# Two-layer trunk: biased attention with S5 scan, then forget-gated attention

A Trainium2 kernel in Tile, and a series of changes to it. Each change is traced through the code, then its result is given.

The kernel runs an even layer (biased attention beside an S5 scan, both gated) and an odd layer (attention with cumulative forget biases), then a final norm. `project` multiplies activations by weights, each split into high and low F32R parts. `next_w` streams the weights through four `wr` slots and three `wh`/`wl` slots, and sums build up in three `ps_acc` banks. ScalarE and VectorE evacuate PSUM, GpSimd does masks and some elementwise work, and the SP queue carries most loads and stores. SBUF pools are opened and closed in a stack on two sides, and Tile derives the semaphores and slot waits from the tile accesses.

## The inputs

The reference program's inputs, by name, type and shape:

~~~text
x: float32 [1, 256, 2048]
norm_even_g: float32 [1, 2048]
w_in_even: float32 [1, 2048, 6144]
rel_bias: float32 [1, 16, 257]
s5_lambda_re: float32 [1, 64, 64]
s5_lambda_im: float32 [1, 64, 64]
s5_log_dt: float32 [1, 64]
s5_b_re: float32 [1, 64, 64, 16]
s5_b_im: float32 [1, 64, 64, 16]
s5_c_re: float32 [1, 64, 16, 64]
s5_c_im: float32 [1, 64, 16, 64]
s5_d: float32 [1, 64, 16]
w_glu: float32 [1, 1024, 1024]
b_glu: float32 [1, 1024]
w_out_even: float32 [1, 2048, 2048]
norm_odd_g: float32 [1, 2048]
w_in_odd: float32 [1, 2048, 8208]
b_forget: float32 [1, 16]
w_out_odd: float32 [1, 2048, 2048]
final_norm_g: float32 [2048]
~~~

## The kernel

This version passes the check below.

~~~python
import math
from contextlib import ExitStack
import concourse.bass as bass
import concourse.tile as tile
from concourse import mybir
from concourse._compat import with_exitstack
from concourse.masks import make_identity
F32 = mybir.dt.float32
F32R = mybir.dt.float32r
AF = mybir.ActivationFunctionType
ALU = mybir.AluOpType
AX = mybir.AxisListType
PSUM = bass.MemoryType.PSUM
DRAM = bass.MemoryType.DRAM
P = 128
L = 256
D = 2048
NT = 512
CK = 2
EPS = 1e-6
NEG = -1.0e30
LOWEST = -3.0e38
AH, AD = 16, 64
CH, CD = 16, 128
G, GC, PS5 = 64, 16, 64
TC, NCH = 8, 32
NGQ = 16
TWO_PI_1 = 6.28125
TWO_PI_2 = 0.0019340515136719
TWO_PI_3 = 2.0 * math.pi - TWO_PI_1 - TWO_PI_2
LN2_1 = 0.693359375
LN2_2 = math.log(2.0) - LN2_1
MAGIC = 12582912.0
PI_F = 3.1415925
@with_exitstack
def trunk(ctx: ExitStack, tc: tile.TileContext, a, out: bass.AP, dbg=None):
    nc = tc.nc
    dbg = dbg or {}
    const = ctx.enter_context(tc.tile_pool(name="const", bufs=1))
    wp = ctx.enter_context(tc.tile_pool(name="wp", bufs=3))
    actp = ctx.enter_context(tc.tile_pool(name="actp", bufs=1))
    dram = ctx.enter_context(tc.tile_pool(name="dram", bufs=1, space=DRAM))
    ps_acc = ctx.enter_context(tc.tile_pool(name="ps_acc", bufs=3, space=PSUM))
    ps_tr = ctx.enter_context(tc.tile_pool(name="ps_tr", bufs=3, space=PSUM))
    ps_sc = ctx.enter_context(tc.tile_pool(name="ps_sc", bufs=2, space=PSUM))
    warm = const.tile([P, 1], F32, name="warm")
    nc.vector.memset(warm, 0.0)
    nc.scalar.activation(warm, warm, AF.Exp)
    gE = const.tile([P, 16], F32, name="gE")
    nc.sync.dma_start(gE, a["gE"])
    xin = a["x"].rearrange("(t p) d -> p t d", p=P)
    ident = const.tile([P, P], F32, name="ident")
    make_identity(nc, ident)
    gO = const.tile([P, 16], F32, name="gO")
    nc.gpsimd.dma_start(gO, a["gO"])
    mhalf = const.tile([P, 2], F32, name="mhalf")
    nc.gpsimd.memset(mhalf, -0.5)
    def rstd_of(parts, name, n=2):
        ms, r, c = (const.tile([P, n], F32, name=f"{w}_{name}") for w in ("ms", "rs", "rc"))
        nc.vector.tensor_reduce(ms, parts, axis=AX.X, op=ALU.add)
        nc.vector.tensor_scalar(ms, ms, 1.0 / D, EPS, op0=ALU.mult, op1=ALU.add)
        nc.gpsimd.tensor_tensor(r, ms, mhalf[:, 0:n], op=ALU.pow)
        nc.vector.tensor_tensor(c, r, r, op=ALU.mult)
        nc.vector.tensor_tensor(c, c, ms, op=ALU.mult)
        nc.vector.tensor_scalar(c, c, -0.5, 1.5, op0=ALU.mult, op1=ALU.add)
        nc.vector.tensor_tensor(r, r, c, op=ALU.mult)
        return r
    def vexp(pool, dst, src, n, key):
        V = nc.vector
        xc, kf, r, p_ = (pool.tile([P, n], F32, name=f"ve{i}_{key}", tag=f"ve{i}", bufs=1) for i in range(4))
        ki = pool.tile([P, n], mybir.dt.int32, name=f"vei_{key}", tag="vei", bufs=1)
        V.tensor_scalar(xc, src, 89.0, -90.0, op0=ALU.min, op1=ALU.max)
        V.tensor_scalar(kf, xc, 1.0 / math.log(2.0), MAGIC, op0=ALU.mult, op1=ALU.add)
        V.tensor_scalar(kf, kf, MAGIC, -127.0, op0=ALU.subtract, op1=ALU.max)
        V.scalar_tensor_tensor(r, kf, -LN2_1, xc, op0=ALU.mult, op1=ALU.add)
        V.scalar_tensor_tensor(r, kf, -LN2_2, r, op0=ALU.mult, op1=ALU.add)
        V.tensor_scalar(kf, kf, 127.0, None, op0=ALU.add)
        V.tensor_copy(ki, kf)
        V.tensor_scalar(ki, ki, 23, None, op0=ALU.logical_shift_left)
        V.tensor_scalar(p_, r, 1.0 / 5040.0, None, op0=ALU.mult)
        for c in (1.0 / 720.0, 1.0 / 120.0, 1.0 / 24.0, 1.0 / 6.0, 0.5, 1.0):
            V.scalar_tensor_tensor(p_, p_, c, r, op0=ALU.add, op1=ALU.mult)
        V.scalar_tensor_tensor(dst, p_, 1.0, ki.bitcast(F32), op0=ALU.add, op1=ALU.mult)
    def split_T(src, c, g, dh, dl, name):
        for half in range(2):
            pt = ps_tr.tile([P, 2, L], F32, name=f"pt_{name}_{c}_{half}", tag="tr")
            for kk in range(2):
                kb = c * 4 + half * 2 + kk
                for t in range(2):
                    nc.tensor.transpose(pt[:, kk, t * P:(t + 1) * P],
                                        src[:, t, kb * P:(kb + 1) * P], ident)
            for kk in range(2):
                kb = c * 4 + half * 2 + kk
                nc.scalar.activation(dh[:, kb, :], pt[:, kk, :], AF.Copy, scale=g[:, kb:kb + 1])
                nc.vector.scalar_tensor_tensor(dl[:, kb, :], pt[:, kk, :], g[:, kb:kb + 1],
                                               dh[:, kb, :].bitcast(F32), op0=ALU.mult, op1=ALU.subtract)
    wpos = [0]
    def next_w(split=None, dst=None):
        i = wpos[0]
        wpos[0] += 1
        raw = wp.tile([P, CK * NT], F32, name=f"wr_{i}", tag="wr", bufs=4)
        if dst:
            wh, wl = dst
        else:
            wh = wp.tile([P, CK * NT], F32R, name=f"wh_{i}", tag="wh", bufs=3)
            wl = wp.tile([P, CK * NT], F32R, name=f"wl_{i}", tag="wl", bufs=3)
        step = NT if split else CK * NT
        for o in range(0, CK * NT, step):
            c = slice(o, o + step)
            nc.sync.dma_start(raw[:, c], a["w"][i][:, c])
            if split:
                split(o // NT)
            nc.scalar.activation(wh[:, c], raw[:, c], AF.Copy)
            nc.vector.tensor_tensor(wl[:, c], raw[:, c], wh[:, c].bitcast(F32), op=ALU.subtract)
        return wh, wl
    def project(ah, al, nkb, name, ready=None, by_token=False):
        acc = [ps_acc.tile([P, NT], F32, name=f"acc_{name}_{t}", tag="acc") for t in range(2)]
        def block(kb, wh, wl, t):
            c = slice(kb % CK * NT, (kb % CK + 1) * NT)
            sh, sl = ah[:, kb, t * P:(t + 1) * P], al[:, kb, t * P:(t + 1) * P]
            nc.tensor.matmul(acc[t], sh, wh[:, c], start=kb == 0, stop=False)
            nc.tensor.matmul(acc[t], sh, wl[:, c], start=False, stop=False)
            nc.tensor.matmul(acc[t], sl, wh[:, c], start=False, stop=kb == nkb - 1)
        if by_token:
            for t in range(2):
                for kb in range(nkb):
                    block(kb, *ready[kb // CK], t)
        else:
            for kc in range(nkb // CK):
                wh, wl = ready[kc] if ready else next_w()
                for kb in range(kc * CK, (kc + 1) * CK):
                    for t in range(2):
                        block(kb, wh, wl, t)
        return acc
    xTh = actp.tile([P, 16, L], F32R, name="xTh", tag="ah")
    xTl = actp.tile([P, 16, L], F32R, name="xTl", tag="al")
    l0 = ctx.enter_context(ExitStack())
    l0p = l0.enter_context(tc.tile_pool(name="l0p", bufs=1))
    s5bx, s5ax = ExitStack(), ExitStack()
    s5b = s5bx.enter_context(tc.tile_pool(name="s5b", bufs=1, side="right", reuse_waits="tile"))
    s5 = s5ax.enter_context(tc.tile_pool(name="s5", bufs=1, side="right", reuse_waits="tile"))
    xt = s5b.tile([P, 2, D], F32, name="xt", tag="X")
    xr = [s5b.tile([P, 8, L], F32, name=f"xTr_{c}", tag=t_) for c, t_ in enumerate(("un", "uT"))]
    pre = []
    def x_block(kb):
        src = xr[kb // 8][:, kb % 8, :]
        nc.scalar.activation(xTh[:, kb, :], src, AF.Copy, scale=gE[:, kb:kb + 1])
        nc.vector.scalar_tensor_tensor(xTl[:, kb, :], src, gE[:, kb:kb + 1],
                                       xTh[:, kb, :].bitcast(F32), op0=ALU.mult, op1=ALU.subtract)
    for k0, k1 in ((0, 2), (2, 4), (4, 8), (8, 12), (12, 16)):
        nc.sync.dma_start(xr[k0 // 8][:, k0 % 8:k0 % 8 + k1 - k0, :], a["xT"][:, k0:k1, :])
        if k0 == 0:
            pre.append(next_w(split=x_block))
            continue
        for kb in range(k0, k1):
            x_block(kb)
        pre.append(next_w())
        if k0 != 2:
            pre.append(next_w())
    for t in range(2):
        tc.keep_in_program_order(nc.sync.dma_start(xt[:, t, :], xin[:, t, :]))
    r0 = r0q = None
    def rms0(xt):
        parts = const.tile([P, 2, 1], F32, name="ssp0")
        for t in range(2):
            nc.scalar.activation(xt[:, t, :], xt[:, t, :], AF.Square, accum_out=parts[:, t, :])
        r = rstd_of(parts, "0")
        rq = const.tile([P, 2], F32, name="r0q")
        nc.vector.tensor_scalar(rq, r, 1.0 / math.sqrt(AD), None, op0=ALU.mult)
        return r, rq
    u_d = dram.tile([L, G * GC], F32, name="u_d")
    y_d = dram.tile([L, G * GC], F32, name="y_d")
    k_d = dram.tile([NGQ, P, 2 * TC * GC], F32, name="k_d")
    m_d = dram.tile([8, P, 8, TC * GC], F32, name="m_d")
    for n in range(2):
        if n == 0:
            r0, r0q = rms0(xt)
        acc = project(xTh, xTl, 16, f"u{n}", pre if n == 0 else None)
        for t in range(2):
            ut = s5b.tile([P, NT], F32, name=f"ut_{n}_{t}", tag="ut", bufs=2)
            nc.scalar.activation(ut, acc[t], AF.Copy, scale=r0[:, t:t + 1])
            nc.sync.dma_start(u_d[t * P:(t + 1) * P, n * NT:(n + 1) * NT], ut)
        if n == 0:
            def sm(name):
                return s5.tile([P, G], F32, name=name, tag="sm_" + name)
            lr, li, dt = sm("lr"), sm("li"), sm("dt")
            for h in range(2):
                nc.gpsimd.dma_start(lr[h * 64:(h + 1) * 64, :], a["s5lr"])
                nc.gpsimd.dma_start(li[h * 64:(h + 1) * 64, :], a["s5li"])
            nc.gpsimd.dma_start(dt, a["s5dt"].to_broadcast([P, G]))
            dcol = s5.tile([P, NGQ], F32, name="dcol")
            nc.gpsimd.dma_start(dcol, a["s5d"])
            sgn = s5.tile([P, 1], F32, name="sgn")
            nc.vector.memset(sgn[0:64, :], -1.0)
            nc.vector.memset(sgn[64:128, :], 1.0)
            nsgn = s5.tile([P, 1], F32, name="nsgn")
            nc.vector.memset(nsgn[0:64, :], 1.0)
            nc.vector.memset(nsgn[64:128, :], -1.0)
            ddiag = s5.tile([P, NGQ, GC], F32, name="ddiag")
            dmask = s5.tile([P, GC], F32, name="dmask")
            for g4 in range(4):
                nc.vector.tensor_copy(dmask[32 * g4:32 * g4 + 32, :],
                                      ident[32 * g4:32 * g4 + 32, 32 * g4:32 * g4 + GC])
            nc.vector.tensor_tensor(ddiag, dmask.unsqueeze(1).to_broadcast([P, NGQ, GC]),
                                    dcol.unsqueeze(2).to_broadcast([P, NGQ, GC]), op=ALU.mult)
            V = nc.vector
            mag, ang, kk_, ra, sn, cn, t0, t1 = (sm(n_) for n_ in ("mag", "ang", "kk", "ra", "sn", "cn", "t0", "t1"))
            vexp(s5, dt, dt, G, "dt")
            V.tensor_tensor(t0, lr, dt, op=ALU.mult)
            vexp(s5, mag, t0, G, "mag")
            V.tensor_tensor(ang, li, dt, op=ALU.mult)
            V.tensor_scalar(kk_, ang, 1.0 / (2.0 * math.pi), MAGIC, op0=ALU.mult, op1=ALU.add)
            V.tensor_scalar(kk_, kk_, MAGIC, None, op0=ALU.subtract)
            V.scalar_tensor_tensor(ra, kk_, -TWO_PI_1, ang, op0=ALU.mult, op1=ALU.add)
            V.scalar_tensor_tensor(ra, kk_, -TWO_PI_2, ra, op0=ALU.mult, op1=ALU.add)
            V.scalar_tensor_tensor(ra, kk_, -TWO_PI_3, ra, op0=ALU.mult, op1=ALU.add)
            V.tensor_scalar(ra, ra, PI_F, -PI_F, op0=ALU.min, op1=ALU.max)
            nc.scalar.activation(sn, ra, AF.Sin)
            V.tensor_scalar(t1, ra, -1.0, None, op0=ALU.mult)
            V.tensor_tensor(t1, t1, ra, op=ALU.max)
            V.tensor_scalar(t1, t1, -1.0, math.pi / 2, op0=ALU.mult, op1=ALU.add)
            nc.scalar.activation(cn, t1, AF.Sin)
            pr = s5.tile([P, 9, G], F32, name="pr")
            pi = s5.tile([P, 9, G], F32, name="pi")
            V.memset(pr[:, 0, :], 1.0)
            V.memset(pi[:, 0, :], 0.0)
            V.tensor_tensor(pr[:, 1, :], mag, cn, op=ALU.mult)
            V.tensor_tensor(pi[:, 1, :], mag, sn, op=ALU.mult)
            tp = s5.tile([P, 4, G], F32, name="tp")
            for lo_, cnt, mul in ((1, 1, 1), (1, 2, 2), (1, 4, 4)):
                dst = slice(mul + 1, mul + 1 + cnt)
                src = slice(lo_, lo_ + cnt)
                mr = pr[:, mul:mul + 1, :].to_broadcast([P, cnt, G])
                mi = pi[:, mul:mul + 1, :].to_broadcast([P, cnt, G])
                V.tensor_tensor(pr[:, dst, :], pr[:, src, :], mr, op=ALU.mult)
                V.tensor_tensor(tp[:, 0:cnt, :], pi[:, src, :], mi, op=ALU.mult)
                V.tensor_tensor(pr[:, dst, :], pr[:, dst, :], tp[:, 0:cnt, :], op=ALU.subtract)
                V.tensor_tensor(pi[:, dst, :], pi[:, src, :], mr, op=ALU.mult)
                V.tensor_tensor(tp[:, 0:cnt, :], pr[:, src, :], mi, op=ALU.mult)
                V.tensor_tensor(pi[:, dst, :], pi[:, dst, :], tp[:, 0:cnt, :], op=ALU.add)
            psg = s5.tile([P, 9, G], F32, name="psg")
            V.tensor_scalar(psg, pi, sgn, None, op0=ALU.mult)
            den, nr, cr, ci, cs, ncs = (s5.tile([P, G], F32, name=n_, tag="sm_" + t_) for n_, t_ in (
                ("den", "mag"), ("nr", "ang"), ("cr", "cr"), ("ci", "ra"), ("cs", "sn"), ("ncs", "cn")))
            V.tensor_tensor(den, lr, lr, op=ALU.mult)
            V.tensor_tensor(t0, li, li, op=ALU.mult)
            V.tensor_tensor(den, den, t0, op=ALU.add)
            V.reciprocal(den, den)
            V.tensor_scalar(nr, pr[:, 1, :], -1.0, None, op0=ALU.add)
            V.tensor_tensor(cr, nr, lr, op=ALU.mult)
            V.tensor_tensor(t0, pi[:, 1, :], li, op=ALU.mult)
            V.tensor_tensor(cr, cr, t0, op=ALU.add)
            V.tensor_tensor(cr, cr, den, op=ALU.mult)
            V.tensor_tensor(ci, pi[:, 1, :], lr, op=ALU.mult)
            V.tensor_tensor(t0, nr, li, op=ALU.mult)
            V.tensor_tensor(ci, ci, t0, op=ALU.subtract)
            V.tensor_tensor(ci, ci, den, op=ALU.mult)
            V.tensor_scalar(cs, ci, sgn, None, op0=ALU.mult)
            V.tensor_scalar(ncs, ci, nsgn, None, op0=ALU.mult)
            e2 = s5b.tile([P, 2, G], F32, name="e2")
            V.tensor_copy(e2[:, 0, :], psg[:, 8, :])
            V.tensor_scalar(e2[:, 1, :], psg[:, 8, :], -1.0, None, op0=ALU.mult)
            e1t = s5b.tile([P, G], F32, name="e1t")
            V.tensor_copy(e1t, pr[:, 8, :])
            m_in = []
            def tables(e):
                s0 = e * 8
                W = nc.gpsimd
                bc = s5.tile([P, 8, 4, GC], F32, name=f"bc_{e}", tag="bc", bufs=2)
                nc.sync.dma_start(bc, a["s5bc"][:, s0:s0 + 8])
                def gb(t_):
                    return t_[:, s0:s0 + 8].unsqueeze(2).to_broadcast([P, 8, GC])
                bb = s5.tile([P, 8, 32], F32, name=f"bb_{e}", tag="bb", bufs=2)
                W.memset(bb, 0.0)
                bw = s5.tile([P, 8, GC], F32, name=f"bw_{e}", tag="bw", bufs=2)
                tt = s5.tile([P, 8, GC], F32, name=f"tt_{e}", tag="tt", bufs=1)
                cc = s5.tile([P, 2, 8, GC], F32, name=f"cc_{e}", tag="cc", bufs=2)
                V.tensor_tensor(bb[:, :, 0:GC], bc[:, :, 0, :], gb(cr), op=ALU.mult)
                V.tensor_tensor(tt, bc[:, :, 1, :], gb(cs), op=ALU.mult)
                V.tensor_tensor(bb[:, :, 0:GC], bb[:, :, 0:GC], tt, op=ALU.add)
                V.tensor_tensor(bw, bc[:, :, 1, :], gb(cr), op=ALU.mult)
                V.tensor_tensor(tt, bc[:, :, 0, :], gb(ncs), op=ALU.mult)
                V.tensor_tensor(bw, bw, tt, op=ALU.add)
                W.tensor_scalar(cc[:, 0], bc[:, :, 2, :], nsgn, None, op0=ALU.mult)
                W.tensor_scalar(cc[:, 1], bc[:, :, 3, :], -1.0, None, op0=ALU.mult)
                def pw(t_, sl):
                    n_ = len(range(9)[sl])
                    return (t_[:, sl, s0:s0 + 8].rearrange("p l s -> p s l").unsqueeze(3)
                            .to_broadcast([P, 8, n_, GC]))
                w1 = s5.tile([P, 8, TC, GC], F32, name=f"w1_{e}", tag="w1", bufs=2)
                tw = s5.tile([P, 8, 9, GC], F32, name=f"tw_{e}", tag="tw", bufs=1)
                rev = slice(7, None, -1)
                bbb = bb[:, :, 0:GC].unsqueeze(2).to_broadcast([P, 8, TC, GC])
                bwb = bw.unsqueeze(2).to_broadcast([P, 8, TC, GC])
                V.tensor_tensor(w1, pw(pr, rev), bbb, op=ALU.mult)
                V.tensor_tensor(tw[:, :, 0:8, :], pw(psg, rev), bwb, op=ALU.mult)
                V.tensor_tensor(w1, w1, tw[:, :, 0:8, :], op=ALU.add)
                mx = s5.tile([P, 8, 9, GC], F32, name=f"mx_{e}", tag="mx", bufs=2)
                tm = s5.tile([P, 8, 9, GC], F32, name=f"tm_{e}", tag="tm", bufs=1)
                fwd = slice(0, 9)
                W.tensor_tensor(mx, pw(pr, fwd), cc[:, 0].unsqueeze(2).to_broadcast([P, 8, 9, GC]), op=ALU.mult)
                W.tensor_tensor(tm, pw(pi, fwd), cc[:, 1].unsqueeze(2).to_broadcast([P, 8, 9, GC]), op=ALU.mult)
                W.tensor_tensor(mx, mx, tm, op=ALU.add)
                nc.sync.dma_start(m_d[e], mx[:, :, 1:9, :].rearrange("p s l c -> p s (l c)"))
                mi_ = s5b.tile([P, 8, P], F32, name=f"min_{e}", tag="min", bufs=3)
                for q in range(2):
                    pm = ps_tr.tile([P, 4, P], F32, name=f"pm_{e}_{q}", tag="tr")
                    for k in range(4):
                        nc.tensor.transpose(pm[:, k, :], w1[:, q * 4 + k].rearrange("p l c -> p (l c)"), ident)
                    nc.scalar.copy(mi_[:, q * 4:q * 4 + 4, :], pm)
                m_in.append(mi_)
                pk = ps_sc.tile([P, 2, P], F32, name=f"pk_{e}", tag="sc")
                for k in range(2):
                    for g4 in range(4):
                        s_ = k * 4 + g4
                        nc.tensor.matmul(pk[32 * g4:32 * g4 + 32, k, :], bb[:, s_, :],
                                         mx[:, s_, 0:8, :].rearrange("p l c -> p (l c)"),
                                         start=True, stop=True, tile_position=(0, 32 * g4))
                ks = s5.tile([P, 2, 2 * P], F32, name=f"ks_{e}", tag="ks", bufs=1)
                nc.gpsimd.memset(ks[:, :, 0:P], 0.0)
                nc.scalar.copy(ks[:, :, P + GC:], pk[:, :, GC:])
                V.tensor_tensor(ks[:, :, P:P + GC], pk[:, :, 0:GC], ddiag[:, e * 2:e * 2 + 2, :], op=ALU.add)
                nc.sync.dma_start(k_d[e * 2:e * 2 + 2].rearrange("q p w -> p q w"), ks)
            NE_EARLY = 3
            for e in range(NE_EARLY):
                tables(e)
    un = s5b.tile([P, TC, G * GC // 4], F32, name="un", tag="un")
    for g4 in range(4):
        nc.sync.dma_start(un[32 * g4:32 * g4 + 32],
                            u_d[:, g4 * 256:(g4 + 1) * 256].rearrange("(n j) f -> n j f", j=TC))
    uT = s5b.tile([P, NGQ, P], F32, name="uT")
    for b in range(4):
        un4 = s5b.tile([P, 4, TC, GC], F32, name=f"un4_{b}", tag="un4", bufs=1)
        nc.scalar.copy(un4, un[:, :, b * 64:(b + 1) * 64].rearrange("p j (k c) -> p k j c", c=GC))
        pu = ps_tr.tile([P, 4, P], F32, name=f"pu_{b}", tag="tr")
        for k in range(4):
            nc.tensor.transpose(pu[:, k, :], un4[:, k].rearrange("p j c -> p (j c)"), ident)
        nc.scalar.copy(uT[:, b * 4:b * 4 + 4, :], pu)
    X = s5b.tile([P, 2, G, NCH + 1], F32, name="X")
    nc.gpsimd.memset(X[:, :, :, 0:1], 0.0)
    for e in range(8):
        if e >= NE_EARLY:
            tables(e)
        pv = ps_sc.tile([P, 2, P], F32, name=f"pv_{e}", tag="sc")
        for k in range(2):
            for g4 in range(4):
                nc.tensor.matmul(pv[32 * g4:32 * g4 + 32, k, :], uT[:, e * 2 + k, 32 * g4:32 * g4 + 32],
                                 m_in[e][:, k * 4 + g4, :], start=True, stop=True, tile_position=(0, 32 * g4))
        vs = s5b.tile([P, 2, 2, P], F32, name=f"vs_{e}", tag="vs", bufs=2)
        nc.scalar.copy(vs[:, 0], pv)
        nc.vector.tensor_copy(vs[:, 1, :, 0:64], pv[:, :, 64:128])
        nc.vector.tensor_copy(vs[:, 1, :, 64:128], pv[:, :, 0:64])
        pt = ps_tr.tile([P, 2, 2, P], F32, name=f"pvt_{e}", tag="tr")
        for w in range(2):
            for k in range(2):
                nc.tensor.transpose(pt[:, w, k, :], vs[:, w, k, :], ident)
        for w in range(2):
            nc.scalar.copy(X[:, w, e * 8:e * 8 + 8, 1:],
                           pt[:, w].rearrange("p k (g n) -> p (k g) n", n=NCH))
    s5ax.close()
    e1 = e1t.unsqueeze(1).to_broadcast([P, 2, G])
    st1 = s5b.tile([P, 2, G], F32, name="st1")
    st2 = s5b.tile([P, 2, G], F32, name="st2")
    for n in range(1, NCH - 1):
        cur = X[:, :, :, n]
        V.tensor_tensor(st2, e2, X[:, ::-1, :, n], op=ALU.mult)
        V.tensor_tensor(st1, e1, cur, op=ALU.mult)
        V.tensor_tensor(st2, st2, X[:, :, :, n + 1], op=ALU.add)
        V.tensor_tensor(X[:, :, :, n + 1], st1, st2, op=ALU.add)
    zb = l0p.tile([P, 2, 2 * NT], F32, name="zb")
    za = l0p.tile([P, 2, 2 * NT], F32, name="za")
    def gate(z_, nm, n):
        acc = project(xTh, xTl, 16, f"{nm}{n}")
        for t in range(2):
            nc.scalar.activation(z_[:, t, n * NT:(n + 1) * NT], acc[t], AF.Silu, scale=r0[:, t:t + 1])
    gate(zb, "zb", 0)
    gate(za, "za", 0)
    gate(za, "za", 1)
    at = l0.enter_context(tc.tile_pool(name="at", bufs=2, reuse_waits="tile"))
    yTh = at.tile([P, 8, L], F32R, name="yTh", bufs=1)
    yTl = at.tile([P, 8, L], F32R, name="yTl", bufs=1)
    def probs(pool, qT, kT, r, bias0, bias1, key):
        psc = ps_sc.tile([P, 3, P], F32, name=f"psc_{key}", tag="sc")
        nc.tensor.matmul(psc[:, 0, :], qT[r, 0:P], kT[r, 0:P], start=True, stop=True)
        nc.tensor.matmul(psc[:, 1:3, :], qT[r, P:L], kT[r, 0:L], start=True, stop=True)
        lg = pool.tile([P, 3, P], F32, name=f"lg_{key}", tag="lg")
        mx_ = pool.tile([P, 2], F32, name=f"mx_{key}", tag="mxs", bufs=3)
        nc.vector.tensor_tensor_reduce(lg[:, 0, :], psc[:, 0, :], bias0, 1.0, LOWEST,
                                       ALU.add, ALU.max, mx_[:, 0:1])
        nc.vector.tensor_tensor_reduce(lg[:, 1:3, :], psc[:, 1:3, :], bias1, 1.0, LOWEST,
                                       ALU.add, ALU.max, mx_[:, 1:2])
        nm = pool.tile([P, 2], F32, name=f"nm_{key}", tag="nms", bufs=3)
        nc.gpsimd.tensor_scalar(nm, mx_, -1.0, None, op0=ALU.mult)
        sm_ = pool.tile([P, 2], F32, name=f"sm_{key}", tag="sms", bufs=3)
        nc.scalar.activation(lg[:, 0, :], lg[:, 0, :], AF.Exp, bias=nm[:, 0:1], accum_out=sm_[:, 0:1])
        nc.scalar.activation(lg[:, 1:3, :], lg[:, 1:3, :], AF.Exp, bias=nm[:, 1:2], accum_out=sm_[:, 1:2])
        rs = pool.tile([P, 2], F32, name=f"rs_{key}", tag="rss", bufs=10)
        nc.vector.reciprocal(rs, sm_)
        pp = ps_tr.tile([P, 3, P], F32, name=f"pp_{key}", tag="tr")
        for b in range(3):
            nc.tensor.transpose(pp[:, b, :], lg[:, b, :], ident)
        pT = pool.tile([P, 3, P], F32, name=f"pT_{key}", tag="pT", bufs=5)
        nc.vector.tensor_copy(pT, pp)
        return pT, rs
    def out_T(o_, w, dh, dl, kb, key):
        po = ps_tr.tile([P, L], F32, name=f"po_{key}", tag="tr")
        for t in range(2):
            nc.tensor.transpose(po[:, t * P:(t + 1) * P], o_[:, t, :], ident)
        nc.scalar.copy(dh[:, kb, :], po)
        nc.vector.tensor_tensor(dl[:, kb, :], po, dh[:, kb, :].bitcast(F32), op=ALU.subtract)
    def s5_final():
        yn = s5b.tile([P, TC, 256], F32, name="yn", tag="un")
        for e in range(8):
            tt_ = s5b.tile([P, 8, P], F32, name=f"T_{e}", tag="min", bufs=3)
            for j in range(TC):
                nc.sync.dma_start(
                    tt_[j * GC:(j + 1) * GC],
                    k_d[e * 2:e * 2 + 2, :, P - GC * j:2 * P - GC * j]
                    .rearrange("k (g c) w -> c (k g) w", c=32)[0:GC])
            mo = s5b.tile([P, 8, P], F32, name=f"mo_{e}", tag="min", bufs=3)
            nc.sync.dma_start(mo, m_d[e])
            py = ps_sc.tile([P, 2, TC, GC], F32, name=f"py_{e}", tag="sc")
            for k in range(2):
                gq = e * 2 + k
                for g4 in range(4):
                    sl = slice(32 * g4, 32 * g4 + 32)
                    nc.tensor.matmul(py[sl, k], uT[:, gq, sl], tt_[:, k * 4 + g4, :],
                                     start=True, stop=False, tile_position=(0, 32 * g4))
                for g4 in range(4):
                    sl = slice(32 * g4, 32 * g4 + 32)
                    nc.tensor.matmul(py[sl, k], X[:, 0, gq * 4 + g4, 0:NCH], mo[:, k * 4 + g4, :],
                                     start=False, stop=True, tile_position=(0, 32 * g4))
            nc.scalar.activation(
                yn[:, :, e * 32:(e + 1) * 32].rearrange("p i (k c) -> p k i c", c=GC), py, AF.Gelu_apprx_tanh)
        for g4 in range(4):
            nc.sync.dma_start(y_d[:, g4 * 256:(g4 + 1) * 256].rearrange("(n j) f -> n j f", j=TC),
                                yn[32 * g4:32 * g4 + 32])
        for hh in range(2):
            for ih in range(2):
                py = ps_tr.tile([P, 4, P], F32, name=f"pyt_{hh}_{ih}", tag="tr")
                for k in range(4):
                    nc.tensor.transpose(py[:, k, :], yn[:, ih * 4 + k, hh * P:(hh + 1) * P], ident)
                src = py.rearrange("p i (g n) -> p g n i", n=NCH)
                def dst(t_):
                    return (t_.rearrange("p (g h) (n i) -> p h g n i", h=2, i=TC)
                            [:, hh, :, :, ih * 4:ih * 4 + 4])
                nc.scalar.copy(dst(yTh), src)
                nc.vector.tensor_tensor(dst(yTl), src, dst(yTh).bitcast(F32), op=ALU.subtract)
    rbx = a["rbx"]
    for hf in range(2):
        q = at.tile([P, 2, NT], F32, name=f"q_{hf}", tag="qk")
        acc = project(xTh, xTl, 16, f"q{hf}")
        for t in range(2):
            nc.scalar.activation(q[:, t, :], acc[t], AF.Copy, scale=r0q[:, t:t + 1])
        k = at.tile([P, 2, NT], F32, name=f"k_{hf}", tag="qk")
        acc = project(xTh, xTl, 16, f"k{hf}")
        for t in range(2):
            nc.scalar.activation(k[:, t, :], acc[t], AF.Copy, scale=r0[:, t:t + 1])
        work = []
        for hp in range(4):
            pqk = ps_tr.tile([P, 2, L], F32, name=f"pqk_{hf}_{hp}", tag="tr")
            for w, src in ((0, q), (1, k)):
                for t in range(2):
                    nc.tensor.transpose(pqk[:, w, t * P:(t + 1) * P], src[:, t, hp * P:(hp + 1) * P], ident)
            qkT = at.tile([P, 2, L], F32, name=f"qkT_{hf}_{hp}", tag="qkT")
            nc.scalar.copy(qkT, pqk)
            bt = at.tile([P, 2, L], F32, name=f"bt_{hf}_{hp}", tag="bt")
            h0 = hf * 8 + hp * 2
            nc.sync.dma_start(bt, bass.AP(rbx.tensor, rbx.offset + h0 * 384, [[1, P], [384, 2], [1, L]]))
            nc.gpsimd.memset(bt[0:64, :, 0:64], NEG)
            for hh in range(2):
                rr = slice(hh * 64, hh * 64 + 64)
                work.append(probs(at, qkT[:, 0, :], qkT[:, 1, :], rr, bt[:, hh, P - 1::-1], bt[:, hh, ::-1],
                                  f"a{h0 + hh}"))
        if hf == 0:
            s5_final()
            s5bx.close()
            res = ctx.enter_context(tc.tile_pool(name="res", bufs=1, side="right", reuse_waits="tile"))
            x = res.tile([P, 2, D], F32, name="xr")
            catx = l0.enter_context(tc.tile_pool(name="catx", bufs=1, side="right", reuse_waits="tile"))
            cTh = catx.tile([P, 16, L], F32R, name="cTh")
            cTl = catx.tile([P, 16, L], F32R, name="cTl")
        v = at.tile([P, 2, NT], F32, name=f"v_{hf}", tag="v", bufs=1)
        acc = project(xTh, xTl, 16, f"v{hf}")
        for t in range(2):
            nc.scalar.activation(v[:, t, :], acc[t], AF.Copy, scale=r0[:, t:t + 1])
        for hp in range(4):
            po = ps_sc.tile([P, 2, P], F32, name=f"poa_{hf}_{hp}", tag="sc")
            og = at.tile([P, 2, P], F32, name=f"og_{hf}_{hp}", tag="og", bufs=4)
            for hh in range(2):
                pT, rs = work[hp * 2 + hh]
                c = slice(hh * 64, hh * 64 + 64)
                vc = slice(hp * P + hh * 64, hp * P + hh * 64 + 64)
                nc.tensor.matmul(po[:, 0, c], pT[:, 0, :], v[:, 0, vc], start=True, stop=True)
                nc.tensor.matmul(po[:, 1, c], pT[:, 1, :], v[:, 0, vc], start=True, stop=False)
                nc.tensor.matmul(po[:, 1, c], pT[:, 2, :], v[:, 1, vc], start=False, stop=True)
                zc = slice(hf * NT + vc.start, hf * NT + vc.stop)
                for t in range(2):
                    nc.vector.scalar_tensor_tensor(og[:, t, c], po[:, t, c], rs[:, t:t + 1], za[:, t, zc],
                                                   op0=ALU.mult, op1=ALU.mult)
            out_T(og, P, cTh, cTl, hf * 4 + hp, f"a{hf}_{hp}")
    if "yd" in dbg:
        nc.gpsimd.dma_start(dbg["yd"], y_d)
    gate(zb, "zb", 1)
    for t in range(2):
        for n in range(2):
            y = at.tile([P, NT], F32, name=f"y_{t}_{n}", tag="y")
            nc.sync.dma_start(y, y_d[t * P:(t + 1) * P, n * NT:(n + 1) * NT])
            zs = zb[:, t, n * NT:(n + 1) * NT]
            nc.gpsimd.tensor_tensor(zs, zs, y, op=ALU.mult)
    for n in range(2):
        bg = at.tile([P, NT], F32, name=f"bg_{n}", tag="bt")
        nc.sync.dma_start(bg, a["bglu"][:, n * NT:(n + 1) * NT].to_broadcast([P, NT]))
        acc = project(yTh, yTl, 8, f"glu{n}")
        ob = at.tile([P, 2, NT], F32, name=f"ob_{n}", tag="qk")
        for t in range(2):
            nc.vector.tensor_tensor(ob[:, t, :], acc[t], bg, op=ALU.add)
            nc.scalar.activation(ob[:, t, :], ob[:, t, :], AF.Sigmoid)
            nc.vector.tensor_tensor(ob[:, t, :], ob[:, t, :], zb[:, t, n * NT:(n + 1) * NT], op=ALU.mult)
        for k in range(4):
            out_T(ob[:, :, k * P:(k + 1) * P], P, cTh, cTl, 8 + n * 4 + k, f"b{n}_{k}")
    nc.sync.dma_start(x, xin)
    if "ct" in dbg:
        nc.gpsimd.dma_start(dbg["ct"], cTh.bitcast(F32))
    x1Th = actp.tile([P, 16, L], F32R, name="x1Th", tag="ah")
    x1Tl = actp.tile([P, 16, L], F32R, name="x1Tl", tag="al")
    ssp1 = const.tile([P, 2, 4], F32, name="ssp1")
    for n in range(4):
        acc = project(cTh, cTl, 16, f"oe{n}")
        for t in range(2):
            xs = x[:, t, n * NT:(n + 1) * NT]
            nc.vector.tensor_tensor(xs, acc[t], xs, op=ALU.add)
            sq = wp.tile([P, NT], F32, name=f"sq1_{n}_{t}", tag="sq", bufs=2)
            nc.scalar.activation(sq, xs, AF.Square, accum_out=ssp1[:, t, n:n + 1])
        split_T(x, n, gO, x1Th, x1Tl, "x1")
    l0.close()
    if "x1" in dbg:
        nc.gpsimd.dma_start(dbg["x1"].rearrange("(t p) d -> p t d", p=P), x)
    l1 = ctx.enter_context(tc.tile_pool(name="l1", bufs=2))
    r1 = rstd_of(ssp1, "1")
    r1q = const.tile([P, 2], F32, name="r1q")
    nc.vector.tensor_scalar(r1q, r1, 1.0 / math.sqrt(CD), None, op0=ALU.mult)
    oTh = l1.tile([P, 16, L], F32R, name="oTh", bufs=1)
    oTl = l1.tile([P, 16, L], F32R, name="oTl", bufs=1)
    def forget():
        tri = const.tile([P, 3 * P], F32, name="tri")
        nc.gpsimd.memset(tri[:, 0:P], 0.0)
        nc.gpsimd.memset(tri[:, P:3 * P], 1.0)
        nc.gpsimd.affine_select(tri[:, P:2 * P], tri[:, P:2 * P], pattern=[[1, P]], compare_op=ALU.is_ge,
                                fill=0.0, base=0, channel_multiplier=-1)
        wfr = l1.tile([P, 16 * CH], F32, name="wfr", bufs=1)
        nc.sync.dma_start(wfr, a["wf"])
        wfh = l1.tile([P, 16, CH], F32R, name="wfh", bufs=1)
        wfl = l1.tile([P, 16, CH], F32R, name="wfl", bufs=1)
        wf3 = wfr.rearrange("p (k h) -> p k h", h=CH)
        nc.scalar.copy(wfh, wf3)
        nc.vector.tensor_tensor(wfl, wf3, wfh.bitcast(F32), op=ALU.subtract)
        bf = l1.tile([P, CH], F32, name="bf", bufs=1)
        nc.sync.dma_start(bf, a["bf"].to_broadcast([P, CH]))
        pf = ps_sc.tile([P, L], F32, name="pf", tag="sc")
        for kb in range(16):
            nc.tensor.matmul(pf[0:CH, :], wfh[:, kb, :], x1Th[:, kb, :], start=kb == 0, stop=False)
            nc.tensor.matmul(pf[0:CH, :], wfl[:, kb, :], x1Th[:, kb, :], start=False, stop=False)
            nc.tensor.matmul(pf[0:CH, :], wfh[:, kb, :], x1Tl[:, kb, :], start=False, stop=kb == 15)
        fsb = l1.tile([CH, L], F32, name="fsb", bufs=1)
        nc.scalar.copy(fsb, pf[0:CH, :])
        pft = ps_tr.tile([P, 2, CH], F32, name="pft", tag="tr")
        for t in range(2):
            nc.tensor.transpose(pft[:, t, :], fsb[:, t * P:(t + 1) * P], ident[0:CH, 0:CH])
        fx = l1.tile([P, 2, CH], F32, name="fx", bufs=1)
        for t in range(2):
            nc.vector.scalar_tensor_tensor(fx[:, t, :], pft[:, t, :], r1[:, t:t + 1], bf, op0=ALU.mult, op1=ALU.add)
        lf = l1.tile([P, 2, CH], F32, name="lf", bufs=1)
        nc.scalar.activation(lf, fx, AF.Abs)
        lf2, fx2 = lf.rearrange("p t h -> p (t h)"), fx.rearrange("p t h -> p (t h)")
        fe = l1.tile([P, 2 * CH], F32, name="fe", bufs=1)
        fl = l1.tile([P, 2 * CH], F32, name="fl", bufs=1)
        nc.vector.tensor_scalar(fe, lf2, -1.0, None, op0=ALU.mult)
        vexp(l1, fe, fe, 2 * CH, "fe")
        nc.vector.tensor_scalar(fe, fe, 1.0, None, op0=ALU.add)
        nc.scalar.activation(fl, fe, AF.Ln)
        nc.vector.tensor_scalar(lf2, fl, -1.0, None, op0=ALU.mult)
        vexp(l1, lf2, lf2, 2 * CH, "fl")
        nc.vector.tensor_tensor(fe, fe, lf2, op=ALU.mult)
        nc.vector.scalar_tensor_tensor(fl, fe, -1.0, fl, op0=ALU.add, op1=ALU.add)
        nc.vector.scalar_tensor_tensor(lf2, fx2, 0.0, fl, op0=ALU.min, op1=ALU.subtract)
        pc = ps_sc.tile([P, 2, CH], F32, name="pc", tag="sc")
        U = tri[:, P:2 * P]
        nc.tensor.matmul(pc[:, 0, :], U, lf[:, 0, :], start=True, stop=True)
        nc.tensor.matmul(pc[:, 1, :], tri[:, 2 * P:3 * P], lf[:, 0, :], start=True, stop=False)
        nc.tensor.matmul(pc[:, 1, :], U, lf[:, 1, :], start=False, stop=True)
        cum = l1.tile([P, 2, CH], F32, name="cum", bufs=1)
        nc.vector.tensor_copy(cum, pc)
        pct = ps_sc.tile([P, L], F32, name="pct", tag="sc")
        nc.tensor.matmul(pct[0:CH, :], lf[:, 0, :], tri[:, P:3 * P], start=True, stop=False)
        nc.tensor.matmul(pct[0:CH, :], lf[:, 1, :], tri[:, 0:2 * P], start=False, stop=True)
        nck = l1.tile([CH, L], F32, name="nck", bufs=1)
        nc.scalar.activation(nck, pct[0:CH, :], AF.Copy, scale=-1.0)
        nck_d = dram.tile([CH, L], F32, name="nck_d")
        nc.sync.dma_start(nck_d, nck)
        return cum, nck_d
    for g in range(4):
        q = l1.tile([P, 2, NT], F32, name=f"cq_{g}", tag="cqk")
        acc = project(x1Th, x1Tl, 16, f"cq{g}")
        for t in range(2):
            nc.scalar.activation(q[:, t, :], acc[t], AF.Copy, scale=r1q[:, t:t + 1])
        if g == 0:
            cum, nck_d = forget()
        k = l1.tile([P, 2, NT], F32, name=f"ck_{g}", tag="cqk")
        acc = project(x1Th, x1Tl, 16, f"ck{g}")
        for t in range(2):
            nc.scalar.activation(k[:, t, :], acc[t], AF.Copy, scale=r1[:, t:t + 1])
        ckb = l1.tile([P, 4, L], F32, name=f"ckb_{g}", tag="ckb")
        nc.sync.dma_start(ckb, nck_d[g * 4:g * 4 + 4, :].rearrange("h l -> (h l)").unsqueeze(0)
                          .to_broadcast([P, 4 * L]))
        work = []
        for hh in range(4):
            h = g * 4 + hh
            pqk = ps_tr.tile([P, 2, L], F32, name=f"pcqk_{h}", tag="tr")
            for w, src in ((0, q), (1, k)):
                for t in range(2):
                    nc.tensor.transpose(pqk[:, w, t * P:(t + 1) * P], src[:, t, hh * P:(hh + 1) * P], ident)
            qkT = l1.tile([P, 2, L], F32, name=f"cqkT_{h}", tag="cqkT")
            nc.scalar.copy(qkT, pqk)
            bt = l1.tile([P, 3, P], F32, name=f"cbt_{h}", tag="cbt")
            W = nc.gpsimd
            W.tensor_scalar(bt[:, 0, :], ckb[:, hh, 0:P], cum[:, 0, h:h + 1], None, op0=ALU.add)
            W.tensor_scalar(bt[:, 1:3, :], ckb[:, hh, :], cum[:, 1, h:h + 1], None, op0=ALU.add)
            for b in (0, 2):
                W.affine_select(bt[:, b, :], bt[:, b, :], pattern=[[-1, P]], compare_op=ALU.is_ge,
                                fill=NEG, base=0, channel_multiplier=1)
            work.append(probs(l1, qkT[:, 0, :], qkT[:, 1, :], slice(0, P), bt[:, 0, :], bt[:, 1:3, :], f"c{h}"))
        v = l1.tile([P, 2, NT], F32, name=f"cv_{g}", tag="cv", bufs=1)
        acc = project(x1Th, x1Tl, 16, f"cv{g}")
        for t in range(2):
            nc.scalar.activation(v[:, t, :], acc[t], AF.Copy, scale=r1[:, t:t + 1])
        z = l1.tile([P, 2, NT], F32, name=f"cz_{g}", tag="cz", bufs=1)
        acc = project(x1Th, x1Tl, 16, f"cz{g}")
        for t in range(2):
            nc.scalar.activation(z[:, t, :], acc[t], AF.Silu, scale=r1[:, t:t + 1])
        for hh in range(4):
            h = g * 4 + hh
            pT, rs = work[hh]
            po = ps_sc.tile([P, 2, P], F32, name=f"poc_{h}", tag="sc")
            og = l1.tile([P, 2, P], F32, name=f"cog_{h}", tag="cog")
            vc = slice(hh * P, (hh + 1) * P)
            nc.tensor.matmul(po[:, 0, :], pT[:, 0, :], v[:, 0, vc], start=True, stop=True)
            nc.tensor.matmul(po[:, 1, :], pT[:, 1, :], v[:, 0, vc], start=True, stop=False)
            nc.tensor.matmul(po[:, 1, :], pT[:, 2, :], v[:, 1, vc], start=False, stop=True)
            for t in range(2):
                nc.vector.scalar_tensor_tensor(og[:, t, :], po[:, t, :], rs[:, t:t + 1], z[:, t, vc],
                                               op0=ALU.mult, op1=ALU.mult)
            out_T(og, P, oTh, oTl, h, f"c{h}")
    gF = l1.tile([P, D], F32, name="gF", bufs=1)
    nc.sync.dma_start(gF, a["gF"].to_broadcast([P, D]))
    ssp2 = const.tile([P, 2, 4], F32, name="ssp2")
    ov = out.rearrange("(t p) d -> p t d", p=P)
    def add_tile(n, acc, t):
        xs = x[:, t, n * NT:(n + 1) * NT]
        nc.vector.tensor_tensor(xs, acc[t], xs, op=ALU.add)
        sq = wp.tile([P, NT], F32, name=f"sq2_{n}_{t}", tag="sq", bufs=2)
        nc.scalar.activation(sq, xs, AF.Square, accum_out=ssp2[:, t, n:n + 1])
        return xs
    for n in range(3):
        acc = project(oTh, oTl, 16, f"oo{n}")
        for t in range(2):
            xs = add_tile(n, acc, t)
            nc.gpsimd.tensor_tensor(xs, xs, gF[:, n * NT:(n + 1) * NT], op=ALU.mult)
    lh = actp.tile([P, 4, CK * NT], F32R, name="lh", tag="ah")
    ll = actp.tile([P, 4, CK * NT], F32R, name="ll", tag="al")
    lx = [l1.tile([P, CK * NT], F32R, name=f"lx{i}", tag="cqk") for i in range(2)]
    held = [next_w(dst=None if i < 3 else (lh[:, i - 3, :], ll[:, i - 3, :]) if i < 7 else lx) for i in range(8)]
    acc = project(oTh, oTl, 16, "oo3", held, by_token=True)
    for t in range(2):
        xs = add_tile(3, acc, t)
        r2 = rstd_of(ssp2[:, t:t + 1, :], f"2{t}", 1)
        nc.vector.scalar_tensor_tensor(xs, xs, r2, gF[:, 3 * NT:], op0=ALU.mult, op1=ALU.mult)
        nc.sync.dma_start(ov[:, t, 3 * NT:], xs)
        for c in range(3):
            xs = x[:, t, c * NT:(c + 1) * NT]
            if c == 0:
                nc.scalar.activation(xs, xs, AF.Copy, scale=r2)
            else:
                nc.vector.tensor_scalar(xs, xs, r2, None, op0=ALU.mult)
            nc.sync.dma_start(ov[:, t, c * NT:(c + 1) * NT], xs)
def _lay(inputs):
    import numpy as np
    f = {k: np.asarray(v) for k, v in inputs.items()}
    def tiles(w, n0, n1):
        w = w[:, n0 * NT:n1 * NT]
        K, N = w.shape
        w = w.reshape(K // (CK * P), CK, P, N // NT, NT).transpose(3, 0, 2, 1, 4)
        return w.reshape(-1, P, CK * NT)
    we, wo = f["w_in_even"][0], f["w_in_odd"][0]
    q, k, v, u, za, zb = 0, 2, 4, 6, 8, 10
    order = [u, u + 1, zb, za, za + 1, q, k, v, q + 1, k + 1, v + 1, zb + 1]
    parts = [tiles(we, n, n + 1) for n in order]
    parts.append(tiles(f["w_glu"][0], 0, 2))
    parts.append(tiles(f["w_out_even"][0], 0, 4))
    for g in range(4):
        parts += [tiles(wo, n, n + 1) for n in (g, 4 + g, 8 + g, 12 + g)]
    parts.append(tiles(f["w_out_odd"][0], 0, 4))
    perm = np.array([(s % 4) * NGQ + s // 4 for s in range(G)])
    def lanes(re, im):
        return np.concatenate([re, im], 0)
    bre, bim = (f[n][0].transpose(1, 0, 2)[:, perm] for n in ("s5_b_re", "s5_b_im"))
    cre, cim = (f[n][0].transpose(2, 0, 1)[:, perm] for n in ("s5_c_re", "s5_c_im"))
    bc = np.stack([lanes(bre, bim), lanes(bim, bre), lanes(cre, cim), lanes(cim, cre)], 2)
    d = f["s5_d"][0].reshape(4, NGQ, GC).transpose(0, 2, 1)
    dpad = np.zeros((4, 32, NGQ), d.dtype)
    dpad[:, :GC] = d
    rb = f["rel_bias"][0]
    ext = np.concatenate([rb[:, 1:], np.repeat(rb[:, 256:], 128, 1)], 1)
    return {
        "x": f["x"][0],
        "xT": f["x"][0].T.reshape(16, P, L).transpose(1, 0, 2),
        "w": np.concatenate(parts, 0),
        "wf": wo[:, 4 * D:].reshape(16, P, CH).transpose(1, 0, 2).reshape(P, 16 * CH),
        "gE": f["norm_even_g"][0].reshape(16, P).T,
        "gO": f["norm_odd_g"][0].reshape(16, P).T,
        "gF": f["final_norm_g"].reshape(1, D),
        "rbx": ext,
        "bglu": f["b_glu"],
        "bf": f["b_forget"],
        "s5lr": f["s5_lambda_re"][0][perm].T,
        "s5li": f["s5_lambda_im"][0][perm].T,
        "s5dt": f["s5_log_dt"][0][perm].reshape(1, G),
        "s5d": dpad.reshape(P, NGQ),
        "s5bc": bc,
    }
def _build(arrays, extra=None):
    import concourse.bacc as bacc
    nc = bacc.Bacc("TRN2", target_bir_lowering=False, num_devices=1)
    aps = {n: nc.dram_tensor(f"in_{n}_dram", v.shape, mybir.dt.from_np(v.dtype), kind="ExternalInput").ap()
           for n, v in arrays.items()}
    out = nc.dram_tensor("out_0_dram", (L, D), F32, kind="ExternalOutput").ap()
    dbg = {n: nc.dram_tensor(n, s, F32, kind="ExternalOutput").ap() for n, s in (extra or {}).items()}
    with tile.TileContext(nc, schedule_with_timeline_sim=True) as tc:
        trunk(tc, aps, out, dbg)
    return nc
def kernel(**inputs):
    import numpy as np
    from concourse.bass_utils import run_bass_kernel_spmd
    arrays = {n: np.ascontiguousarray(v) for n, v in _lay(inputs).items()}
    nc = _build(arrays)
    r = run_bass_kernel_spmd(nc, [{f"in_{n}_dram": v for n, v in arrays.items()}], core_ids=[0])
    return r.results[0]["out_0_dram"].reshape(1, L, D)
~~~

## The check

Each version is built for the chip and then run in the instruction-level simulator with its race detector on. The run must end, and the outputs must be finite and agree with the reference within bounds. A version can fail by a data race (a PSUM bank conflict among them), a semaphore race, a deadlock, NaN or inf, wrong values, a read of memory that it has not written, or a refusal by the build. The simulator fills memory that was never written with NaN and refuses most reads of bytes that still belong to an earlier tile. Tile gives a tile its slot at its first write; tiles of one tag take their slots in the order in which the code first writes them, while other ready work may be reordered; a deadlock over slots is found when the kernel is built.

## Change 1, to the kernel above

~~~diff
--- before.py
+++ after.py
@@ -534,8 +534,6 @@
             nc.scalar.activation(sq, xs, AF.Square, accum_out=ssp1[:, t, n:n + 1])
         split_T(x, n, gO, x1Th, x1Tl, "x1")
     l0.close()
-    if "x1" in dbg:
-        nc.gpsimd.dma_start(dbg["x1"].rearrange("(t p) d -> p t d", p=P), x)
     l1 = ctx.enter_context(tc.tile_pool(name="l1", bufs=2))
     r1 = rstd_of(ssp1, "1")
     r1q = const.tile([P, 2], F32, name="r1q")
@@ -543,7 +541,7 @@
     oTh = l1.tile([P, 16, L], F32R, name="oTh", bufs=1)
     oTl = l1.tile([P, 16, L], F32R, name="oTl", bufs=1)
     def forget():
-        tri = const.tile([P, 3 * P], F32, name="tri")
+        tri = l1.tile([P, 3 * P], F32, name="tri", bufs=1)
         nc.gpsimd.memset(tri[:, 0:P], 0.0)
         nc.gpsimd.memset(tri[:, P:3 * P], 1.0)
         nc.gpsimd.affine_select(tri[:, P:2 * P], tri[:, P:2 * P], pattern=[[1, P]], compare_op=ALU.is_ge,
~~~

The change allocates `tri` from pool `l1` with `bufs=1` instead of from `const`, and drops the optional debug copy of `x` into `dbg["x1"]`. Two things are to be checked: whether the `nc.gpsimd` writes that fill `tri` come after the last accesses to the `l0` tiles whose bytes it takes, and whether `l1` with `tri` added fits in SBUF beside `const`, `wp`, `actp` and `res`.

`l1` opens after `l0.close()`, so on the left it starts where `l0p` started, after `const`, `wp` and `actp`. The first write of `tri` is `nc.gpsimd.memset(tri[:, 0:P], 0.0)`. It reads nothing, so its order against the `l0` work rests on byte reuse. Tile builds one release per tile that depends on all of that tile's accessors, and a write into reused bytes waits for it. The last accessors of `l0` tiles are the `glu` gating, its `out_T` transposes and the `oe3` matmuls on `cTh` and `cTl`. None of them reads an `l1` tile, so the wait cannot circle. `tri` is the only tile of its tag, so no later tile takes its slot before the `pc` and `pct` matmuls.

Without `tri`, `l1` holds 90.4 KiB per partition: 32 for `oTh` and `oTl`, 24 for `cqk`, `ckb` and `gF`, 34.4 for the rest. `tri` adds 1.5. With `const` 1.2, `wp` 44, `actp` 32 and `res` 16 the sum is 185.1 KiB, below the roughly 208 KiB that the Trainium skill's SBUF page gives. `_build(arrays)` leaves `dbg` empty, so the dropped copy never ran.

Verdict: it passes the check.

Result: the version passed the check.

## Change 2, to the kernel above

~~~diff
--- before.py
+++ after.py
@@ -519,14 +519,12 @@
             nc.vector.tensor_tensor(ob[:, t, :], ob[:, t, :], zb[:, t, n * NT:(n + 1) * NT], op=ALU.mult)
         for k in range(4):
             out_T(ob[:, :, k * P:(k + 1) * P], P, cTh, cTl, 8 + n * 4 + k, f"b{n}_{k}")
-    nc.sync.dma_start(x, xin)
-    if "ct" in dbg:
-        nc.gpsimd.dma_start(dbg["ct"], cTh.bitcast(F32))
     x1Th = actp.tile([P, 16, L], F32R, name="x1Th", tag="ah")
     x1Tl = actp.tile([P, 16, L], F32R, name="x1Tl", tag="al")
     ssp1 = const.tile([P, 2, 4], F32, name="ssp1")
     for n in range(4):
         acc = project(cTh, cTl, 16, f"oe{n}")
+        tc.keep_in_program_order(nc.sync.dma_start(x[:, :, n * NT:(n + 1) * NT], xin[:, :, n * NT:(n + 1) * NT]))
         for t in range(2):
             xs = x[:, t, n * NT:(n + 1) * NT]
             nc.vector.tensor_tensor(xs, acc[t], xs, op=ALU.add)
~~~

The change replaces the single load of `x` with four column loads, each kept in program order after a `project(cTh, cTl, ...)` call, and drops the `ct` debug copy. Two things are to be checked: whether every column of `x` read by the add and by `split_T` has been loaded by then, and whether the kept loads can issue among the `next_w` loads without a circular wait.

Load `n` writes `x[:, :, n * NT:(n + 1) * NT]`, both token halves of columns 512n to 512n+511. The add reads `x[:, t, n * NT:(n + 1) * NT]`, the same columns. In `split_T`, `kb` runs from 4n to 4n+3 in steps of 128 columns, the same block again. Each read follows its load in the code, so Tile makes it wait for that DMA's completion. No load touches a block already summed, and four blocks fill all 2048 columns for the odd layer.

On SP, load `n` stands behind the eight `next_w` loads of `oe{n}` and ahead of those of `oe{n+1}`. For its bytes it waits only for those of `s5b`, whose accessors all precede `s5bx.close()`. Weight loads wait through `wr`, `wh` and `wl` for matmuls, and those for `acc`. Two projections need four `acc` tiles over three slots, so `oe{n+1}` waits for an add of block `n`, hence for load `n`, which is already ahead of its weight loads. The chain ends at `oe0`, whose slots come from `glu` adds that do not read `x`. Every wait points backwards.

Verdict: it passes the check.

Result: the version passed the check.

## Change 3, on top of change 1

~~~diff
--- before.py
+++ after.py
@@ -527,6 +527,7 @@
     ssp1 = const.tile([P, 2, 4], F32, name="ssp1")
     for n in range(4):
         acc = project(cTh, cTl, 16, f"oe{n}")
+        tc.keep_in_program_order(nc.sync.dma_start(x[:, :, n * NT:(n + 1) * NT], xin[:, :, n * NT:(n + 1) * NT]))
         for t in range(2):
             xs = x[:, t, n * NT:(n + 1) * NT]
             nc.vector.tensor_tensor(xs, acc[t], xs, op=ALU.add)
@@ -541,7 +542,7 @@
     oTh = l1.tile([P, 16, L], F32R, name="oTh", bufs=1)
     oTl = l1.tile([P, 16, L], F32R, name="oTl", bufs=1)
     def forget():
-        tri = l1.tile([P, 3 * P], F32, name="tri", bufs=1)
+        tri = const.tile([P, 3 * P], F32, name="tri")
         nc.gpsimd.memset(tri[:, 0:P], 0.0)
         nc.gpsimd.memset(tri[:, P:3 * P], 1.0)
         nc.gpsimd.affine_select(tri[:, P:2 * P], tri[:, P:2 * P], pattern=[[1, P]], compare_op=ALU.is_ge,
~~~

The change adds a program-ordered load of one column block of `x` after each `oe` projection, leaves `nc.sync.dma_start(x, xin)` in place, and returns `tri` to `const`. Two things are to be checked: whether each block load lands after the whole-tile load and before that block's add into `xs`, and whether the kept loads can issue among the `next_w` loads without a circular wait.

`nc.sync.dma_start(x, xin)` is the first write of `x`; the kept load for `n` writes columns 512n to 512n+511 from the same `xin`. The Trainium skill's DMA page says that one queue does not order two DMAs, but Tile records the write after write and makes the second wait for the first's completion. The add for block `n` reads those columns after the kept load and waits for it. Earlier adds changed only blocks below `n`, so no sum is overwritten.

Kept load 0 waits for the whole-tile load, which for its bytes waits only for `s5b` bytes released by work before `s5bx.close()`. Behind kept load `n` stand the weight loads of `oe{n+1}`. Their slots need matmuls, and the fourth `acc` tile over three slots needs an add of block `n`, so it needs a load already ahead on SP. No wait points forward.

`tri` in `const` shares bytes with nothing. The fullest point there is `const` 2.7, `wp` 44, `actp` 32, `l0p` 16, `s5b` 56.25 and `at` 55.1 KiB: 206.1 of about 208.

Verdict: it passes the check.

Result: the version passed the check.

## Change 4, to the kernel above

~~~diff
--- before.py
+++ after.py
@@ -157,8 +157,6 @@
         pre.append(next_w())
         if k0 != 2:
             pre.append(next_w())
-    for t in range(2):
-        tc.keep_in_program_order(nc.sync.dma_start(xt[:, t, :], xin[:, t, :]))
     r0 = r0q = None
     def rms0(xt):
         parts = const.tile([P, 2, 1], F32, name="ssp0")
@@ -172,14 +170,26 @@
     y_d = dram.tile([L, G * GC], F32, name="y_d")
     k_d = dram.tile([NGQ, P, 2 * TC * GC], F32, name="k_d")
     m_d = dram.tile([8, P, 8, TC * GC], F32, name="m_d")
+    uts = []
     for n in range(2):
-        if n == 0:
+        if n == 1:
+            pre = [next_w() for _ in range(3)]
+            for t in range(2):
+                tc.keep_in_program_order(nc.sync.dma_start(xt[:, t, :], xin[:, t, :]))
+                pre += [next_w() for _ in range(2)]
             r0, r0q = rms0(xt)
-        acc = project(xTh, xTl, 16, f"u{n}", pre if n == 0 else None)
-        for t in range(2):
-            ut = s5b.tile([P, NT], F32, name=f"ut_{n}_{t}", tag="ut", bufs=2)
-            nc.scalar.activation(ut, acc[t], AF.Copy, scale=r0[:, t:t + 1])
-            nc.sync.dma_start(u_d[t * P:(t + 1) * P, n * NT:(n + 1) * NT], ut)
+            pre.append(next_w())
+        acc = project(xTh, xTl, 16, f"u{n}", pre)
+        for t in range(2):
+            ut = s5b.tile([P, NT], F32, name=f"ut_{n}_{t}", tag="ut", bufs=4)
+            uts.append(ut)
+            if n == 0:
+                nc.scalar.copy(ut, acc[t])
+            else:
+                nc.scalar.activation(ut, acc[t], AF.Copy, scale=r0[:, t:t + 1])
+                nc.vector.tensor_scalar(uts[t], uts[t], r0[:, t:t + 1], None, op0=ALU.mult)
+                for m in range(2):
+                    nc.sync.dma_start(u_d[t * P:(t + 1) * P, m * NT:(m + 1) * NT], uts[m * 2 + t])
         if n == 0:
             def sm(name):
                 return s5.tile([P, G], F32, name=name, tag="sm_" + name)
~~~

The change delays the `xt` loads and `rms0` to the second `u` projection, keeps the first half unscaled in `ut` tiles with `bufs=4`, and scales and stores both halves afterwards. Two things are to be checked: whether the eight `next_w` pairs in `pre` can pass through three `wh` and `wl` slots without deadlock, and whether the enlarged `s5b` fits in SBUF beside `s5` and later `at`.

`pre` for `u1` holds 3 + 2 + 2 + 1 = 8 pairs over three `wh` and `wl` slots. The fourth pair waits for the matmuls on `pre[0]`. Those need `acc_u1_0`, which takes the third `acc` slot, and `acc_u1_1`, whose slot is freed by `nc.scalar.copy(ut, acc[t])` of the first half. That copy needs no `r0`, and the kept `xt` loads write the first tile of tag `X`, so the chain ends without a circle.

`s5b` holds 16.5 KiB for `X`, 16 for `un` and `uT`, 12 for `min`, 4 for `vs`, 3.75 for `un4`, `st1`, `st2`, `e2` and `e1t`, and now 4 × 2 = 8 for `ut`: 60.25 KiB. On the left side stand `const` 2.7, `wp` 44, `actp` 32 and `l0p` 16. `s5` adds 50.7, giving 205.7 of the roughly 208 KiB in the Trainium skill's SBUF page.

After `s5ax.close()` the pool `at` opens while `s5b` stays open until `s5bx.close()`. `at` needs 16 for `yTh` and `yTl`, 8 for `qk`, 7.5 for `pT`, 20 for `qkT`, `bt`, `v`, `og`, `y`, and 3.6 for `lg` and the statistics: 55.1 KiB. Only 53 remain, so the pool cannot be placed.

Verdict: the build refuses it.

Result: the version was refused by the build.

~~~text
ValueError: Not enough space for pool "at" with 55.09375 kb per partition, max_allocated=0 in MemoryType.SB. There was 52.875 kb per partition left
  Pool allocated at kernel.py:389
  line 755, in kernel: nc = _build(arrays)
  line 749, in _build: trunk(tc, aps, out, dbg)
~~~
